# A change to a kernel

A Trainium2 kernel in raw Bass. Each change is traced through the code before it is run; then its result is given, and at the end why.

## The inputs

From the reference program:

~~~python
D_MODEL = 1024
BATCH = 1
SEQ = 256
DEPTH = 2
CHUNK = 64
N_A_LAYERS = max(1, DEPTH // 2)
N_B_LAYERS = DEPTH - N_A_LAYERS
N_HEADS = 16
HEAD_DIM = D_MODEL // N_HEADS
Q_BLOCK = 128
CONV_K = 31
N_EXPERTS = 16
N_GROUPS = 4
EXPERTS_PER_GROUP = N_EXPERTS // N_GROUPS
TOP_K = 2
D_EXPERT = D_MODEL
MOE_BLOCK = 256
ALPHA = (2.0 * DEPTH) ** 0.25
BETA = (8.0 * DEPTH) ** -0.25
LN_EPS = 1e-5
kernel_name = "yoco_conformer_fox_grouped_moe_deepnorm"
_drawn_inputs = setup_inputs
def setup_inputs(seed: int = 0) -> dict:
    key = jax.random.key(seed)
    ks = jax.random.split(key, 32)
    D, H, F, E = D_MODEL, N_HEADS, D_EXPERT, N_EXPERTS
    f32 = jnp.float32
    def nrm(i, shape, scale):
        return jax.random.normal(ks[i], shape, f32) * scale
    w_kvf = jnp.concatenate([
        nrm(20, (D, D), D ** -0.5),
        nrm(21, (D, D), BETA * D ** -0.5),
        nrm(22, (D, H), 0.1 * D ** -0.5)], axis=1)
    return {
        "x": nrm(0, (BATCH, SEQ, D), 1.0),
        "c": nrm(1, (BATCH, D), 1.0),
        "w_ada": nrm(2, (DEPTH, D, 6 * D), 0.1 * D ** -0.5),
        "b_ada": nrm(3, (DEPTH, 6 * D), 0.01),
        "ln_mix_g": 1.0 + nrm(4, (DEPTH, D), 0.02),
        "ln_mix_b": nrm(5, (DEPTH, D), 0.02),
        "ln_ffn_g": 1.0 + nrm(6, (DEPTH, D), 0.02),
        "ln_ffn_b": nrm(7, (DEPTH, D), 0.02),
        "w_pw1": nrm(8, (N_A_LAYERS, D, 2 * D), D ** -0.5),
        "b_pw1": nrm(9, (N_A_LAYERS, 2 * D), 0.01),
        "w_dw": nrm(10, (N_A_LAYERS, CONV_K, 1, D), CONV_K ** -0.5),
        "b_dw": nrm(11, (N_A_LAYERS, D), 0.01),
        "conv_ln_g": 1.0 + nrm(12, (N_A_LAYERS, D), 0.02),
        "conv_ln_b": nrm(13, (N_A_LAYERS, D), 0.02),
        "w_pw2": nrm(14, (N_A_LAYERS, D, D), BETA * D ** -0.5),
        "b_pw2": nrm(15, (N_A_LAYERS, D), 0.01),
        "w_ada_kv": nrm(16, (D, 2 * D), 0.1 * D ** -0.5),
        "b_ada_kv": nrm(17, (2 * D,), 0.01),
        "w_kvf": w_kvf,
        "b_f": 1.0 + 4.0 * jax.random.uniform(ks[23], (H,), f32),
        "w_q": nrm(24, (N_B_LAYERS, D, D), D ** -0.5),
        "w_o": nrm(25, (N_B_LAYERS, D, D), BETA * D ** -0.5),
        "router_w": nrm(26, (D, E), D ** -0.5),
        "router_b": nrm(27, (E,), 0.01),
        "w_gate": nrm(28, (DEPTH, E, D, F), D ** -0.5),
        "w_up": nrm(29, (DEPTH, E, D, F), D ** -0.5),
        "w_down": nrm(30, (DEPTH, E, F, D), BETA * F ** -0.5),
    }
def setup_inputs(seed=0):
    import zlib
    import numpy as np
    out = dict(_drawn_inputs(seed))
    spreads = {}
    factors = {'b_pw1': 3.617, 'conv_ln_g': 3.615, 'b_ada_kv': 4.046}
    for name, (base, spread) in spreads.items():
        noise = np.random.default_rng([zlib.crc32(name.encode()), seed]).standard_normal(out[name].shape)
        drawn = base * np.exp(spread * noise) if base else spread * noise
        out[name] = __import__('jax').numpy.asarray(drawn.astype(out[name].dtype))
    for name, factor in factors.items():
        out[name] = (out[name] * factor).astype(out[name].dtype)
    return out
~~~

## The kernel

This version passes the check below. Parts that the changes do not touch are left out, as marked.

~~~python
import collections
import math
from contextlib import ExitStack
import concourse.bass as bass
from concourse import mybir
F32 = mybir.dt.float32
I32 = mybir.dt.int32
ALU = mybir.AluOpType
ACT = mybir.ActivationFunctionType
AX = mybir.AxisListType
P = 128
BANK = 512
SLOTS = 32
STRIPS = 4
# ... lines 15 to 17 left out
def trunk_kernel(nc, x, c, w_ada, b_ada, ln_mix_g, ln_mix_b, ln_ffn_g, ln_ffn_b,
# ... lines 19 to 21 left out
    DEPTH, E, D, F = w_gate.shape
# ... lines 23 to 25 left out
    HD = D // HEADS
    GROUPS, PER = 4, 4
    TT = SEQ // P
    KD = D // P
    KH = KD // 2
    HALF = D // 2
    PAD = TAPS - 1
    ALPHA = (2.0 * DEPTH) ** 0.25
    assert (D, F, TT, HD, E, DEPTH) == (1024, 1024, 2, 64, GROUPS * PER, 2)
    QUART = D // STRIPS
    NC = QUART // P
    assert HALF == BANK and SLOTS * STRIPS == P
    ROW_BA, ROW_BB, ROW_BDW, ROW_LNG, ROW_LNB = range(TAPS, TAPS + 5)
# ... lines 39 to 59 left out
    home, earlier, visit, opens = [], [], [], {}
# ... lines 61 to 72 left out
        earlier.append(None if i in opens else last_in.get(s))
# ... lines 74 to 98 left out
    with ctx:
        def sb(name, shape, dt=F32):
            return ctx.enter_context(nc.sbuf_tensor(name, shape, dt))
        def sem(name):
            return ctx.enter_context(nc.semaphore(name))
# ... lines 104 to 106 left out
        xs = sb("xs", [P, TT, D])
        hs = sb("hs", [P, TT, D])
        work = sb("work", [P, 7168 + KD * SEQ])
        hT = work[:, 7168:7168 + KD * SEQ].rearrange("p (k t) -> p k t", k=KD)
        modv = [sb(f"modv{l}", [P, 3, BANK]) for l in range(DEPTH)]
# ... lines 112 to 120 left out
        before = sb("before", [P, P])
        upto = sb("upto", [P, P])
        ones = sb("ones", [P, P])
# ... lines 124 to 128 left out
        slots = sb("slots", [P, SLOTS])
        limits = sb("limits", [P, SEQ // SLOTS])
        ahead = sb("ahead", [P, E, E])
# ... lines 132 to 139 stand in the diff
        r_p = sb("r_p", [P, TT, E])
        r_rk = sb("r_rk", [P, 2 * GROUPS, PER])
        r_sel = sb("r_sel", [P, TT, E])
# ... lines 143 to 154 left out
        def part(n, **kw):
            a = work[:, at[0]:at[0] + n]
            at[0] += n
            return a.rearrange(kw["to"], **{k: v for k, v in kw.items() if k != "to"}) if kw else a
        Xg = part(QUART)
        XT = part(QUART, to="p (c s) -> p c s", c=NC)
        hh = part(QUART)
        MOST = SEQ // SLOTS
        hhT_all = part(MOST * QUART)
        hhT = part(QUART, to="p (c s) -> p c s", c=NC)
        yb = part(QUART)
        G = part(TT * SLOTS, to="p (t s) -> p t s", t=TT)
        GW = [part(TT * P, to="p (t r s) -> p t r s", t=TT, r=STRIPS) for _ in range(2)]
        GWT = part(SEQ)
        r_over = part(E * SEQ // SLOTS, to="p (e m) -> p e m", e=E)
        r_before = part(E * E, to="p (e f) -> p e f", e=E)
        r_hit = part(TT * E, to="p (t e) -> p t e", t=TT)
# ... lines 172 to 177 stand in the diff
        at[0] = 0
        U = part(KD * (SEQ + PAD + 1), to="p (k t) -> p k t", k=KD)
        CV = part(KD * SEQ, to="p (k t) -> p k t", k=KD)
        colrows = part(D)
        brow = part(D)
        SG = part(2 * SEQ, to="p (b t) -> p b t", b=2)
        crstd = part(SEQ)
        taps4 = CV[:, KD - 1, :].rearrange("p (g k m) -> p g k m", g=4, k=KD)
        at[0] = 0
        KT = part(KD * SEQ, to="p (k t) -> p k t", k=KD)
        QT = part(KD * SEQ, to="p (k t) -> p k t", k=KD)
        V = part(TT * D, to="p (t d) -> p t d", t=TT)
        fz = part(SEQ)
        fe = part(SEQ)
# ... lines 192 to 204 left out
        PS = ctx.enter_context(nc.psum_tensor("PS", [P, 8, BANK], F32))
        B_GATE, B_UP, B_Y, B_M = 4, 5, 6, 7
        gate_ps, up_ps, X_ps, XT_ps = (PS[:, b, 0:QUART] for b in (4, 5, 6, 7))
        hhT_ps, y_ps, GWT_ps = (PS[:, b, QUART:2 * QUART] for b in (4, 7, 6))
        def sums(t, s):
            at = QUART * (STRIPS * t + s) if STRIPS == 2 else BANK * s + QUART * t
            return PS[:, at // BANK, at % BANK:at % BANK + QUART]
# ... lines 212 to 237 left out
        col_done = sem("col_done")
        col_copied = sem("col_copied")
# ... lines 240 to 243 left out
        n_half = sem("n_half")
# ... lines 245 to 249 left out
        spread_used = sem("spread_used")
        h_ready = sem("h_ready")
# ... lines 252 to 262 left out
        cnorm_ready = sem("cnorm_ready")
        z_ready = sem("z_ready")
        y_ready = sem("y_ready")
# ... lines 266 to 272 stand in the diff
        logits_done = sem("logits_done")
        lmax_ready = sem("lmax_ready")
        lexp_ready = sem("lexp_ready")
# ... lines 276 to 296 left out
        down_done = sem("down_done")
# ... lines 298 to 301 left out
        late_on = sem("late_on")
        combined = sem("combined")
        counted = sem("counted")
# ... lines 305 to 310 stand in the diff
        v_copied = sem("v_copied")
        f_done = sem("f_done")
# ... lines 313 to 339 left out
        def shifted(n):
            tile = hT[:, :, :].rearrange("p k t -> p (k t)")
# ... lines 342 to 347 stand in the diff
            tile = hs[:, :, :].rearrange("p t d -> p (t d)")
            return tile[:, (i % 2) * D:(i % 2 + 1) * D].rearrange("p (g m c) -> p g m c", g=4, c=32)
        CONSTS = 26
        COLROWS = 16 * 5
# ... lines 352 to 358 stand in the diff
        block = ctx.enter_context(nc.Block())
        @block.sync
# ... lines 361 to 401 left out
        def _(pool):
            pool.memset(modv[0][:, :, :], 0.0).then_inc(mods_zeroed, 1)
            pool.memset(modv[1][:, :, :], 0.0).then_inc(mods_zeroed, 1)
# ... lines 405 to 409 left out
            pool.memset(ones[:, :], 1.0).then_inc(consts, 1)
# ... lines 411 to 443 left out
            for h in range(2):
                pool.dma_start(rw[:, KH * h:KH * (h + 1), :],
                              router_w[HALF * h:HALF * (h + 1), :].rearrange("(p k) e -> p k e", p=P)).then_inc(router_in, 16)
            pool.dma_start(rbias[:, :], router_b.rearrange("(o e) -> o e", o=1).to_broadcast([P, E])).then_inc(router_in, 16)
            for h in range(2):
                pool.dma_start(wf[:, KH * h:KH * (h + 1), :],
                              w_kvf[HALF * h:HALF * (h + 1), 2 * D:2 * D + HEADS].rearrange("(p k) e -> p k e", p=P)).then_inc(router_in, 16)
# ... lines 451 to 462 left out
            def affine(to, gain, offset, scale, shift):
                pool.tensor_tensor(acol[:, to, 0, :], lncol[:, :, gain], mcol[:, scale[0], scale[1], :], ALU.mult).then_inc(acol_part, 1)
                pool.tensor_tensor(acol[:, to, 1, :], lncol[:, :, offset], mcol[:, scale[0], scale[1], :], ALU.mult).then_inc(acol_part, 1)
                parts_made[0] += 2
                pool.wait_ge(acol_part, parts_made[0])
                pool.tensor_tensor(acol[:, to, 1, :], acol[:, to, 1, :], mcol[:, shift[0], shift[1], :], ALU.add).then_inc(acol_ready, 1)
# ... lines 469 to 486 left out
            pool.wait_ge(spread_used, SPREADS0)
# ... lines 488 to 493 left out
        def _(act):
# ... lines 495 to 498 left out
            for t in range(TT):
                act.dma_start(xs[:, t, :], x[0, t * P:(t + 1) * P, :]).then_inc(x_in, 16)
# ... lines 501 to 515 left out
            def copy_hT(scale, shift, ready=None):
                if ready is not None:
                    act.wait_ge(acol_ready, ready)
                for b in (0, 2):
                    act.wait_ge(h_turned, 4 * turned[0] + b + 1)
                    for k in (2 * b, 2 * b + 1):
                        last = act.activation(hT[:, k, :], PS[:, b, (k % 2) * SEQ:(k % 2 + 1) * SEQ], ACT.Identity,
                                              bias=shift[:, k:k + 1], scale=scale[:, k:k + 1])
# ... lines 524 to 526 left out
            def copy_cols(bank, groups):
                cols[0] += 1
                act.wait_ge(col_done, cols[0])
# ... lines 530 to 560 stand in the diff
                act.activation(parts[:, 0, :], PS[:, B_GATE, 0:SEQ], ACT.Copy).then_inc(parts_kept, 1)
                act.wait_ge(lmax_ready, l + 1)
                act.activation(r_ex[:, :, :], r_ex[:, :, :], ACT.Exp).then_inc(lexp_ready, 1)
                def take_x(n):
                    act.wait_ge(X_summed, n + l)
                    act.activation(Xg, X_ps, ACT.Copy).then_inc(X_copied, 1)
                def hidden_of(n, j):
                    act.wait_ge(gate_done, n)
                    act.activation(hh, gate_ps, ACT.Silu).then_inc(sil_ready, 1)
                    take_x(n + 1)
                    act.wait_ge(hh_turned, n)
                    act.activation(hhT_all[:, bass.ds(j * QUART, QUART)], hhT_ps, ACT.Copy).then_inc(hhT_kept, 1)
                def result_of(n, j):
# ... lines 574 to 587 stand in the diff
                        hidden_of(act.snap(n_act) + 1, j)
                        act.reg_add(n_act, n_act, 1)
                    with act.Fori(0, blocks) as j:
# ... lines 591 to 600 left out
            act.activation(colv[:, :, :], PS[:, 6, 0:KD * 40].rearrange("p (k r) -> p k r", r=40)[:, :, 0:NROWS],
                           ACT.Copy).then_inc(cols_copied, 1)
            def copy_taps():
                act.wait_ge(taps_spread, 1)
                spread4 = PS[:, 7, 0:4 * 64].rearrange("p (g k m) -> p g k m", g=4, k=KD)
                act.activation(taps4[:, :, :, 0:FOURS - 1], spread4[:, :, :, 0:FOURS - 1], ACT.Copy).then_inc(taps_copied, 1)
                act.activation(taps4[0:96, :, :, FOURS - 1:FOURS], spread4[0:96, :, :, FOURS - 1:FOURS],
                               ACT.Copy).then_inc(taps_copied, 1)
                act.activation(lncol[:, :, :], PS[:, 6, 384:384 + 8 * KD].rearrange("p (k r) -> p k r", r=8),
                               ACT.Copy).then_inc(lncol_copied, 1)
            act.wait_ge(cols_copied, 1)
            for f in range(KD):
# ... lines 613 to 615 left out
                act.activation(SG[:, f % 2, :], PS[:, f, SEQ:2 * SEQ], ACT.Sigmoid,
                               bias=colv[:, f, ROW_BB:ROW_BB + 1]).then_inc(sig_ready, 1)
                if f == 1:
                    copy_taps()
            def take_shifted(n):
# ... lines 621 to 623 left out
                act.activation(shifted(n), PS[:, 1 + n % 3, 0:SHIFTED], ACT.Copy).then_inc(shift_copied, 1)
            def take_conv(i):
                f = CONV_PE[i]
                act.wait_ge(shift_used, 4 * (i + 1))
                act.activation(CV[:, f, :], PS[:, f, 0:SEQ], ACT.Identity,
                               bias=colv[:, f, ROW_BDW:ROW_BDW + 1]).then_inc(conv_ready, 1)
# ... lines 630 to 639 left out
            act.activation(crstd, PS[:, 5, 0:SEQ], ACT.Sqrt, scale=1.0 / D, bias=eps[:, 0:1]).then_inc(csd_ready, 1)
            for k in range(KD):
                act.wait_ge(cnorm_ready, k + 1)
                act.activation(hT[:, k, :], CV[:, k, :], ACT.Silu, bias=colv[:, k, ROW_LNB:ROW_LNB + 1],
                               scale=colv[:, k, ROW_LNG:ROW_LNG + 1]).then_inc(z_ready, 1)
# ... lines 645 to 650 left out
            for b in range(4):
                act.wait_ge(k_done, 1)
                act.activation(KT[:, 2 * b:2 * b + 2, :], PS[:, b, :].rearrange("p (k t) -> p k t", k=2),
                               ACT.Copy).then_inc(k_copied, 1)
            act.wait_ge(fz_ready, 1)
            act.activation(fe[0:HEADS, :], fe[0:HEADS, :], ACT.Exp, scale=-1.0).then_inc(fe_ready, 1)
            act.wait_ge(fe_ready, 1)
            act.activation(fe[0:HEADS, :], fe[0:HEADS, :], ACT.Ln, bias=ones[0:HEADS, 0:1]).then_inc(fln_ready, 1)
            copy_hT(acol[:, OF_Q, 0, :], acol[:, OF_Q, 1, :], 3)
            def take_q(i):
                act.wait_ge(q_done, i + 1)
                act.activation(QT[:, i, :], PS[:, (i + 1) % 2, SEQ:2 * SEQ], ACT.Copy,
                               scale=float(HD) ** -0.5).then_inc(q_copied, 1)
# ... lines 664 to 674 left out
            def take_pT(i):
# ... lines 676 to 678 left out
                act.activation(PRT[1], PS[:, 3, 0:3 * P], ACT.Copy).then_inc(pT_copied, 1)
            def take_o(i):
                act.wait_ge(o_done, i + 1)
                act.activation(QT[:, i, :], PS[:, i % 2, 0:SEQ], ACT.Copy).then_inc(o_copied, 1)
# ... lines 683 to 690 left out
                    take_o(i - 2)
                if 1 <= i <= PAIRS:
                    take_pT(i - 1)
# ... lines 694 to 699 stand in the diff
                act.wait_ge(x_done, t + 1)
                act.dma_start(out[0, t * P:(t + 1) * P, :], xs[:, t, :]).then_inc(out_done, 16)
            act.wait_ge(out_done, 16 * TT)
        @block.tensor
        def _(pe):
# ... lines 705 to 731 left out
            spreads = [0]
            def spread_row(row, bank):
                n = spreads[0]
                if n >= 2:
                    pe.wait_ge(spread_used, n - 1)
                for i in range(2):
                    r, v = row(i)
                    last = pe.matmul(PS[:, bank + i, :], ones[r:r + 1, :], v, start=True, stop=True)
                    if i == 0:
# ... lines 741 to 746 stand in the diff
                        at = 16 * i + 4 * j
                        last = pe.matmul(PS[:, bank, at:at + 4], tile[:, g, j:BANK:4], ident[:, 0:P:32],
                                         start=True, stop=True, skip_group_check=True)
# ... lines 750 to 752 left out
            def spread_mod(tile, v, bank):
                def row(i):
                    q = 2 * (v % 2) + i
                    return 32 * q, tile[32 * q:32 * q + 1, v // 2, :]
                spread_row(row, bank)
            def spread_ln(r, bank):
                spread_row(lambda i: (32 * r, lnrows[32 * r:32 * r + 1, i * BANK:(i + 1) * BANK]), bank)
# ... lines 760 to 769 left out
            def turn_n(norms):
                pe.wait_ge(h_ready, norms)
                pe.wait_ge(n_half, norms)
# ... lines 773 to 794 left out
            def project_T(index, banks, done, between=()):
                for h in range(2):
                    arrived(index + h)
                    for kk in range(KH):
                        k = KH * h + kk
                        for f in range(KD):
                            last = pe.matmul(PS[:, banks + f // 2, (f % 2) * SEQ:(f % 2 + 1) * SEQ],
                                             quarter(index + h, kk, KH)[:, f * P:(f + 1) * P], hT[:, k, :],
                                             start=(k == 0 and f % 2 == 0), stop=(k == KD - 1),
                                             skip_group_check=True)
# ... lines 805 to 812 left out
            def moe(index, l):
# ... lines 814 to 839 left out
                pe.matmul(PS[:, B_M, 0:E], ones[:, :], r_sel[:, 1, :], start=False, stop=True).then_inc(pos_done, 1)
# ... lines 841 to 845 left out
                def sum_x(n):
                    pe.wait_ge(G_built, n + l)
                    for t in range(TT):
                        for q in range(STRIPS):
                            last = pe.matmul(X_ps[SLOTS * q:SLOTS * (q + 1), :], G[:, t, :],
                                             hs[:, t, q * QUART:(q + 1) * QUART], start=(t == 0),
                                             stop=(t == TT - 1), tile_position=(0, SLOTS * q),
                                             skip_group_check=True)
# ... lines 854 to 861 left out
                def strips(load, h, rows, dst, signal):
                    arrived(load + h)
                    for kk in range(KH):
                        q, cc = divmod(KH * h + kk, NC)
                        for s in range(STRIPS):
                            last = pe.matmul(dst[SLOTS * s:SLOTS * (s + 1), :], rows[:, cc, SLOTS * q:SLOTS * (q + 1)],
                                             quarter(load + h, kk, KH)[:, QUART * s:QUART * (s + 1)],
                                             start=(h == 0 and kk == 0), stop=(h == 1 and kk == KH - 1),
                                             tile_position=(0, SLOTS * s), skip_group_check=True)
# ... lines 871 to 883 left out
                def combine(n, closes=False):
                    pe.wait_ge(yb_copied, n)
                    pe.wait_ge(GWT_copied, n)
                    for t in range(TT):
                        for s in range(STRIPS):
                            last = pe.matmul(sums(t, s),
# ... lines 890 to 892 left out
                                      skip_group_check=True)
                            if closes and t == TT - 1:
                                last.then_inc(sums_done, 1)
# ... lines 896 to 907 left out
                def result_of(n, load):
                    turn_gw(n)
                    combine(n)
                    pe.wait_ge(hhT_copied, n)
                    pe.wait_ge(XT_copied, pe.snap(n_pe) + (l + 1))
# ... lines 913 to 918 stand in the diff
                    blocks = pe.value_load(blocks_i[0:1, e:e + 1], min_val=1, max_val=MOST)
                    with pe.Fori(0, blocks):
# ... lines 921 to 927 stand in the diff
                combine(pe.snap(m_pe) + 1, closes=True)
            n_pe = ctx.enter_context(pe.register("blocks_pe"))
# ... lines 930 to 936 left out
            turn_h(lambda t, k: by_chunk(xs[:, t, :])[:, k // KH, k % KH, :])
# ... lines 938 to 940 left out
            columns(5, ((modv[0], 0),))
# ... lines 942 to 947 left out
            for f in range(KD):
                if f == 2:
                    pe.wait_ge(cols_copied, 1)
                    pe.wait_ge(lnr_in, 16 * 4)
                    for k in range(KD):
                        pe.matmul(PS[:, 6, 384 + 8 * k:392 + 8 * k], by_chunk(brow[32:40, :])[:, k // KH, k % KH, :],
                                  ident[32:40, 32:40], start=True, stop=True, tile_position=(32, 0),
                                  skip_group_check=True)
                    for q in range(4):
                        for s in range(4):
                            of_shift = colv[:, :, s:TAPS:4]
                            last = pe.matmul(PS[32 * s:32 * s + 32, 7, 64 * q:64 * (q + 1)].rearrange("p (k m) -> p k m", k=KD)[:, :, 0:of_shift.shape[2]],
                                             ident[:, 32 * q:32 * q + 32], of_shift, start=True, stop=True,
                                             tile_position=(0, 32 * s), skip_group_check=True)
# ... lines 962 to 979 left out
            def shift_u(i):
                f = CONV_PE[i]
                pe.wait_ge(u_ready, f + 1)
                for q in range(4):
# ... lines 984 to 986 left out
                    for s in range(4):
                        last = pe.matmul(PS[32 * s:32 * s + 32, 1 + n % 3, 0:SHIFTED], ident[:, 32 * q:32 * q + 32],
                                         U[:, f, s:s + SHIFTED], start=True, stop=True, tile_position=(0, 32 * s),
                                         skip_group_check=True)
                    last.then_inc(u_shifted, 1)
            def conv_fours(i):
# ... lines 993 to 995 left out
                for m in range(FOURS):
                    for q in range(4):
                        last = pe.matmul(PS[32 * q:32 * q + 32, f, 0:SEQ], stacks(i)[:, q, m, :],
                                         shifted(4 * i + q)[:, 4 * m:4 * m + SEQ], start=(m == 0), stop=(m == FOURS - 1),
                                         tile_position=(0, 32 * q), skip_group_check=True)
# ... lines 1001 to 1014 left out
            for k in range(KD):
                pe.wait_ge(sq_ready, k + 1)
                last = pe.matmul(PS[:, 5, 0:SEQ], ones[:, :], hflat[:, k * SEQ:(k + 1) * SEQ],
# ... lines 1018 to 1024 left out
            for t in range(TT):
                for q in range(2):
                    last = pe.matmul(PS[:, 2 * t + q, :], ones[0:1, :], brow[0:1, q * BANK:(q + 1) * BANK],
                                     start=False, stop=True)
            last.then_inc(y_ready, 1)
# ... lines 1030 to 1040 stand in the diff
            h_there()
            def ffn_rows():
                pe.wait_ge(ada_added, 6)
                columns(4, ((modv[1], 1),))
# ... lines 1045 to 1048 left out
            pe.wait_ge(spread_used, SPREADS0)
# ... lines 1050 to 1080 left out
            for r in (0, HD):
                pe.matmul(PS[r:r + HEADS, 3, 0:P], ltok[:, 0, :], upto[:, :], start=True, stop=True,
                          tile_position=(0, r), skip_group_check=True)
                pe.matmul(PS[r:r + HEADS, 3, P:2 * P], ltok[:, 0, :], ones[:, :], start=True, stop=False,
                          tile_position=(0, r), skip_group_check=True)
                last = pe.matmul(PS[r:r + HEADS, 3, P:2 * P], ltok[:, 1, :], upto[:, :], start=False, stop=True,
                                 tile_position=(0, r), skip_group_check=True)
# ... lines 1088 to 1091 left out
            def scores(i):
# ... lines 1093 to 1095 left out
                for t in range(TT):
# ... lines 1097 to 1101 left out
                    for r in range(2):
                        h = slice(HD * r, HD * r + HD)
                        one = HD * r + 2 * i + r
                        last = pe.matmul(PS[:, 4 + 2 * (i % 2) + r, o:o + n], ident[h, one:one + 1].to_broadcast([HD, P]),
                                         nfc[h, 0:n], start=False, stop=True, tile_position=(HD * r, 0),
                                         skip_group_check=True)
# ... lines 1108 to 1119 left out
            def weigh(i):
# ... lines 1121 to 1124 left out
                for n in range(3):
                    t, k = (0, 1, 1)[n], (0, 0, 1)[n]
                    for r in range(2):
                        h = 2 * i + r
                        last = pe.matmul(PS[HD * r:HD * r + HD, i % 2, t * P:(t + 1) * P], V[:, k, h * HD:(h + 1) * HD],
                                         PRT[r][:, n * P:(n + 1) * P], start=(n != 2), stop=(n != 1),
                                         tile_position=(0, HD * r), skip_group_check=True)
# ... lines 1132 to 1142 left out
            project(L_WO, 0, y_ready, rows=QT)
            spread_mod(modv[1], 2, 4)
            ada(L_ADA1_G2, 6)
# ... lines 1146 to 1153 stand in the diff
        def _(dve):
            chain = [0]
            def link(ins):
                chain[0] += 1
                ins.then_inc(dchain, 1)
                dve.wait_ge(dchain, chain[0])
            turned, adas, spreads, norms, ys = [0], [0], [0], [0], [0]
            def copy_hT(scale, shift, ready=None):
# ... lines 1162 to 1170 left out
            def add_ada(tile, g, bank):
                adas[0] += 1
                dve.wait_ge(ada_done, adas[0])
                dve.scalar_tensor_tensor(out=tile[:, g, :], in0=tile[:, g, :], scalar=plus1[:, g:g + 1],
                                         in1=PS[:, bank, :], op0=ALU.add, op1=ALU.add).then_inc(ada_added, 1)
            def spread_banks(b):
                dve.wait_ge(spread, spreads[0] + 1)
                spreads[0] += 1
                return PS[:, b:b + 2, :].rearrange("p b n -> p (b n)")
            def with_row(bank, dst, src, op, done=None):
                row = spread_banks(bank)
                for t in range(TT):
                    last = dve.tensor_tensor(dst(t), src(t), row if done is not None else by_chunk(row), op)
                    if done is not None:
                        last.then_inc(done, 1)
                if done is None:
                    last.then_inc(spread_used, 1)
                    dve.wait_ge(spread_used, spreads[0])
            def keep_x(banks):
                x_of = lambda t: by_chunk(xs[:, t, :])
# ... lines 1191 to 1226 stand in the diff
                for t in range(TT):
                    last = dve.tensor_tensor(xs[:, t, :], xs[:, t, :], row, ALU.mult)
                last.then_inc(spread_used, 1)
                dve.wait_ge(spread_used, spreads[0])
                with_row(4, lambda t: xs[:, t, :], lambda t: xs[:, t, :], ALU.add, done)
            def ranks(rank, values, rows):
                n = values.shape[-1]
                mine = values.unsqueeze(3).to_broadcast([P, rows, n, n])
                others = values.unsqueeze(2).to_broadcast([P, rows, n, n])
                dve.tensor_tensor(r_gt[:, 0:rows], others, mine, ALU.is_gt)
                link(dve.tensor_tensor(r_ge[:, 0:rows], others, mine, ALU.is_ge))
                link(dve.tensor_tensor(r_ge[:, 0:rows], r_ge[:, 0:rows],
                                       lower[:, :, :].unsqueeze(1).to_broadcast([P, rows, n, n]), ALU.mult))
                link(dve.tensor_tensor(r_ge[:, 0:rows], r_ge[:, 0:rows], r_gt[:, 0:rows], ALU.max))
                link(dve.tensor_reduce(rank, r_ge[:, 0:rows], AX.X, ALU.add))
            def moe(l):
# ... lines 1243 to 1248 left out
                dve.tensor_tensor(r_ex[:, :, :], r_p[:, :, :], r_s[:, :].unsqueeze(2).to_broadcast([P, TT, E]),
                                  ALU.subtract).then_inc(lmax_ready, 1)
# ... lines 1251 to 1264 left out
                dve.tensor_tensor(selg, selg, gb, ALU.mult).then_inc(sel_ready, 1)
# ... lines 1266 to 1270 left out
                if l == 0:
                    dve.memset(yb, 0.0).then_inc(none_pending, 1)
                dve.wait_ge(none_pending, 2 + l)
                if l == 0:
                    dve.sem_inc(yb_copied, 1)
# ... lines 1276 to 1292 left out
                dve.tensor_reduce(place[1][:, :], r_pos[:, :, :], AX.X, ALU.add).then_inc(counted, 1)
                dve.wait_ge(counted, COUNTED * l + 3)
                dve.tensor_tensor(place[1][:, :], place[1][:, :], place[0][:, :], ALU.subtract).then_inc(counted, 1)
# ... lines 1296 to 1306 left out
                def build_GW(n):
# ... lines 1308 to 1314 left out
                    dve.tensor_tensor(GW[0], GW[0], GW[1], ALU.add).then_inc(GW_built, 1)
                def take_xT(n):
# ... lines 1317 to 1320 left out
                    dve.tensor_tensor(to, XT_ps.rearrange("p (c q s) -> p c q s", c=NC, q=STRIPS), over[0], ALU.mult).then_inc(XT_begun, 1)
                    dve.wait_ge(XT_begun, n + l)
                    dve.tensor_tensor(to, to, over[1], ALU.add).then_inc(XT_copied, 1)
                def hidden_of(n):
                    for i in range(2):
                        last = dve.tensor_scalar(place[i][:, :], place[i][:, :], float(SLOTS), None, ALU.subtract)
# ... lines 1327 to 1331 left out
                    dve.tensor_tensor(hh, hh, up_ps, ALU.mult).then_inc(hh_ready, 1)
                    take_xT(n + 1)
                def result_of(n):
                    for i in range(2):
                        last = dve.tensor_scalar(late[i][:, :], late[i][:, :], float(SLOTS), None, ALU.subtract)
                    last.then_inc(late_on, 1)
                    dve.wait_ge(GW_turned, n)
                    dve.wait_ge(combined, n)
# ... lines 1340 to 1345 stand in the diff
                dve.tensor_tensor(r_hit[:, :, :], r_pos[:, :, :],
                                  place[0][:, :].unsqueeze(2).to_broadcast([P, TT, E]), ALU.is_equal).then_inc(weighed, 1)
                dve.wait_ge(weighed, WEIGHED * l + 1)
                dve.tensor_tensor(r_hit[:, :, :], r_hit[:, :, :], r_wn[:, :, :], ALU.mult).then_inc(weighed, 1)
                dve.wait_ge(weighed, WEIGHED * l + 2)
                dve.tensor_reduce(share[0][:, :], r_hit[:, :, :], AX.X, ALU.add).then_inc(weighed, 1)
                dve.tensor_tensor(r_wn[:, :, :], r_wn[:, :, :], r_hit[:, :, :], ALU.subtract).then_inc(weighed, 1)
                dve.wait_ge(weighed, WEIGHED * l + 4)
                dve.tensor_reduce(share[1][:, :], r_wn[:, :, :], AX.X, ALU.add).then_inc(weighed, 1)
# ... lines 1355 to 1382 left out
            for step, f, *taps in DVE_STEPS:
                if step == "u":
                    dve.wait_ge(sig_ready, f + 1)
                    dve.scalar_tensor_tensor(out=U[:, f, PAD:PAD + SEQ], in0=PS[:, f, 0:SEQ],
                                             scalar=colv[:, f, ROW_BA:ROW_BA + 1], in1=SG[:, f % 2, :],
                                             op0=ALU.add, op1=ALU.mult).then_inc(u_ready, 1)
                    continue
                first, count = taps
                first = (first,) if isinstance(first, int) else first
                for i in range(count):
                    for fc, j0 in zip(f, first):
# ... lines 1394 to 1398 left out
                        else:
                            dve.wait_ge(dchain, tap_done[fc])
                            ins = dve.scalar_tensor_tensor(out=CV[:, fc, :], in0=U[:, fc, j:j + SEQ],
# ... lines 1402 to 1414 left out
            for k in range(KD):
                dve.scalar_tensor_tensor(out=CV[:, k, :], in0=PS[:, 4, 0:SEQ], scalar=-1.0 / D, in1=CV[:, k, :],
                                         op0=ALU.mult, op1=ALU.add).then_inc(cen_ready, 1)
# ... lines 1418 to 1420 left out
            for k in range(KD):
                dve.tensor_tensor(CV[:, k, :], CV[:, k, :], crstd, ALU.mult).then_inc(cnorm_ready, 1)
# ... lines 1423 to 1429 left out
            for t in range(TT):
                for q in range(2):
                    dve.wait_ge(v_done, 1)
                    dve.tensor_copy(V[:, t, q * BANK:(q + 1) * BANK], PS[:, 4 + 2 * t + q, :]).then_inc(v_copied, 1)
# ... lines 1434 to 1438 left out
            dve.scalar_tensor_tensor(out=fl[0:HEADS, :], in0=fz[0:HEADS, :], scalar=0.0, in1=fe[0:HEADS, :],
                                     op0=ALU.min, op1=ALU.subtract).then_inc(logf_ready, 1)
# ... lines 1441 to 1500 left out
~~~

## The check

Each version is built for the chip and then run in the instruction-level simulator with its race detector on. The run must end, and the outputs must be finite and agree with the reference within bounds. A version can fail by a data race, a semaphore race, a deadlock, NaN or inf, wrong values, a read of memory that it has not written, or a refusal by the build. The simulator fills memory that was never written with NaN and refuses most reads of bytes that still belong to an earlier tile.

## Change 1, to the kernel above

~~~diff
--- before.py
+++ after.py
@@ -132,8 +132,8 @@
         plus1 = sb("plus1", [P, 3])
         lower = sb("lower", [P, PER, PER])
         eps = sb("eps", [P, 1])
-        negm = sb("negm", [P, 1])
-        stats = sb("stats", [P, TT, 2, 6])
+        negm = sb("negm", [P, TT])
+        stats = sb("stats", [P, TT, STRIPS, 6])
         mv = sb("mv", [P, TT, 2])
         rstd = sb("rstd", [P, TT])
         r_ex = sb("r_ex", [P, TT, E])
@@ -172,6 +172,7 @@
         r_pos = part(TT * E, to="p (t e) -> p t e", t=TT)
         r_ge = part(2 * GROUPS * PER * PER, to="p (r i j) -> p r i j", i=PER, j=PER)
         r_gt = part(2 * GROUPS * PER * PER, to="p (r i j) -> p r i j", i=PER, j=PER)
+        g2b = part(QUART)
         assert at[0] <= 7168 + KD * SEQ - EXTRA * KH * D
         spare = work[:, 7168 + KD * SEQ - KH * D:7168 + KD * SEQ]
         parts = work[:, 0:2 * SEQ].rearrange("p (b t) -> p b t", b=2)
@@ -266,7 +267,7 @@
         y_read = sem("y_read")
         ln_var = sem("ln_var")
         ln_sd = sem("ln_sd")
-        sums_zeroed = sem("sums_zeroed")
+        sums_begun = sem("sums_begun")
         logits_parted = sem("logits_parted")
         parts_copied = sem("parts_copied")
         parts_kept = sem("parts_kept")
@@ -305,6 +306,8 @@
         weighed = sem("weighed")
         sums_done = sem("sums_done")
         yb_copied = sem("yb_copied")
+        g2_spread = sem("g2_spread")
+        g2_kept = sem("g2_kept")
         k_done = sem("k_done")
         k_copied = sem("k_copied")
         v_done = sem("v_done")
@@ -342,6 +345,12 @@
             return tile[:, (n % SHIFTS) * SHIFTED:(n % SHIFTS + 1) * SHIFTED]
         def by_chunk(a):
             return a.rearrange("s (h p k) -> s h k p", h=2, k=KH)
+        def sums_chunks(t, h):
+            tile = PS[:, 2 * h:2 * h + 2, QUART * t:QUART * (t + 1)]
+            return tile.rearrange("s b (p k) -> s b p k", k=KH)
+        def hs_chunks(t, h):
+            tile = hs[:, t, h * HALF:(h + 1) * HALF]
+            return tile.rearrange("s (k b p) -> s b p k", b=2, k=KH)
         def chunks(tile, t):
             return tile[:, t, :].rearrange("s (h k p) -> s h k p", h=2, k=KH)
         def stacks(i):
@@ -352,7 +361,7 @@
         LATER = 16 * 9
         ROUTER = 16 * 6
         ROWS = 16 * 4
-        SPREADS0 = 6
+        SPREADS0 = 5
         MIX_G, MIX_B, FFN_G, FFN_B = 0, 2, 4, 6
         OF_FFN0, OF_KV, OF_Q, OF_FFN1 = range(4)
         COUNTED, WEIGHED = 4, 7
@@ -530,31 +539,34 @@
                 first, n = groups[0], len(groups)
                 act.activation(mcol[:, first:first + n, :, :].rearrange("p g v k -> p (g v k)").rearrange("p (g q j) -> p g j q", g=n, q=4),
                                PS[:, bank, 0:16 * n].rearrange("p (g j q) -> p g j q", g=n, q=4), ACT.Copy).then_inc(col_copied, 1)
+            def keep_g2(l):
+                act.wait_ge(g2_spread, l + 1)
+                act.activation(g2b, PS[:, (7, 6)[l], BANK - QUART:BANK], ACT.Copy).then_inc(g2_kept, 1)
             norms = [0]
             def layer_norm_root(groups=None):
                 l, of_moe = divmod(norms[0] // TT, 2)
-                if of_moe:
-                    act.wait_ge(sums_done, STRIPS * (l + 1))
-                else:
+                if not of_moe:
                     act.wait_ge(y_ready, l + 1)
-                for t in range(TT):
-                    if of_moe:
-                        if STRIPS == 4:
-                            y, dst = PS[:, 0:STRIPS, QUART * t:QUART * (t + 1)], hs[:, t, :].rearrange("p (b n) -> p b n", b=STRIPS)
-                        else:
-                            y, dst = PS[:, 2 * t:2 * t + 2, :].rearrange("p b n -> p (b n)"), hs[:, t, :]
-                    else:
-                        y, dst = PS[:, 2 * t:2 * t + 2, :].rearrange("p b n -> p (b n)"), hs[:, t, :]
-                    act.activation(dst, y, ACT.Copy).then_inc(y_read, 1)
+                    for t in range(TT):
+                        act.activation(hs[:, t, :], PS[:, 2 * t:2 * t + 2, :].rearrange("p b n -> p (b n)"),
+                                       ACT.Copy).then_inc(y_read, 1)
                 if groups is not None:
                     copy_cols(7, groups)
+                if norms[0] == 0:
+                    keep_g2(0)
                 for t in range(TT):
                     act.wait_ge(ln_var, norms[0] + 1)
                     act.activation(rstd[:, t:t + 1], mv[:, t, 1:2], ACT.Sqrt, bias=eps[:, 0:1]).then_inc(ln_sd, 1)
                     norms[0] += 1
                 if norms[0] < 2 * TT * DEPTH:
                     act.wait_ge(shift_ready, norms[0] // TT)
-                    act.activation(chunks(hs, 1), by_chunk(xs[:, 1, :]), ACT.Identity, bias=negm[:, 0:1],
+                    if of_moe:
+                        for t in range(TT):
+                            last = act.activation(hs_chunks(t, 1), sums_chunks(t, 1), ACT.Identity, bias=negm[:, t:t + 1],
+                                                  scale=rstd[:, t:t + 1])
+                        last.then_inc(n_half, 1)
+                        return
+                    act.activation(chunks(hs, 1), by_chunk(xs[:, 1, :]), ACT.Identity, bias=negm[:, 1:2],
                                    scale=rstd[:, 1:2]).then_inc(n_half, 1)
             def moe(l):
                 act.wait_ge(logits_parted, 2 * l + 1)
@@ -574,14 +586,12 @@
                     act.wait_ge(hhT_kept, n + 1)
                     act.activation(hhT.rearrange("p c s -> p (c s)"), hhT_all[:, bass.ds(j * QUART, QUART)],
                                    ACT.Copy).then_inc(hhT_copied, 1)
-                    act.wait_ge(down_done, n)
-                    act.activation(yb, y_ps, ACT.Copy).then_inc(yb_copied, 1)
                 act.wait_ge(routed, l + 1)
                 take_x(act.snap(n_act) + 1)
-                act.wait_ge(spread_used, (3, 9)[l])
+                act.wait_ge(spread_used, (3, 8)[l])
                 for b in range(4):
-                    act.activation(PS[:, b, :], ones[:, 0:1].to_broadcast([P, BANK]), ACT.Copy,
-                                   scale=0.0).then_inc(sums_zeroed, 1)
+                    act.activation(PS[:, b, :].rearrange("p (t n) -> p t n", t=TT), xs[:, :, b * QUART:(b + 1) * QUART],
+                                   ACT.Copy, scale=ALPHA).then_inc(sums_begun, 1)
                 for e in range(E):
                     blocks = act.value_load(blocks_i[0:1, e:e + 1], min_val=1, max_val=MOST)
                     with act.Fori(0, blocks) as j:
@@ -694,6 +704,7 @@
             layer_norm_root()
             copy_cols(7, (6,))
             copy_hT(acol[:, OF_FFN1, 0, :], acol[:, OF_FFN1, 1, :], 4)
+            keep_g2(1)
             moe(1)
             layer_norm_root()
             for t in range(TT):
@@ -741,6 +752,13 @@
                         behind(last)
                 last.then_inc(spread, 1)
                 spreads[0] += 1
+            def spread_g2(tile, l):
+                for q in range(STRIPS):
+                    r, first = 64 + 32 * (q // 2), QUART * (q % 2)
+                    last = pe.matmul(PS[32 * q:32 * q + 32, (7, 6)[l], BANK - QUART:BANK], ones[r:r + 1, 0:32],
+                                     tile[r:r + 1, 2, first:first + QUART], start=True, stop=True,
+                                     tile_position=(r, 32 * q), skip_group_check=True)
+                last.then_inc(g2_spread, 1)
             def columns(bank, tiles):
                 for i, (tile, g) in enumerate(tiles):
                     for j in range(4):
@@ -913,6 +931,7 @@
                     strips(load + 4, 0, hhT, y_ps, down_half)
                     strips(load + 4, 1, hhT, y_ps, down_done)
                 pe.wait_ge(routed, l + 1)
+                pe.wait_ge(g2_kept, l + 1)
                 sum_x(pe.snap(n_pe) + 1)
                 turn_x(pe.snap(n_pe) + 1)
                 for e in range(E):
@@ -921,7 +940,7 @@
                         hidden_of(pe.snap(n_pe) + 1, index + 6 * e)
                         pe.reg_add(n_pe, n_pe, 1)
                     if e == 0:
-                        pe.wait_ge(sums_zeroed, 4 * (l + 1))
+                        pe.wait_ge(sums_begun, 4 * (l + 1))
                     with pe.Fori(0, blocks):
                         result_of(pe.snap(m_pe) + 1, index + 6 * e)
                         pe.reg_add(m_pe, m_pe, 1)
@@ -1030,11 +1049,11 @@
             pe.wait_ge(ada_added, 3)
             spread_mod(modv[0], 2, 4)
             columns(7, ((modv[0], 1), (modv[0], 2)))
+            spread_g2(modv[0], 0)
             ada(L_ADAKV, 6)
             turn_n(1)
             pe.wait_ge(ada_added, 4)
             moe(L_MOE0, 0)
-            spread_mod(modv[0], 5, 4)
             columns(7, ((modkv, 0), (modv[1], 0)))
             ada(L_ADA1_G1, 6)
             turn_n(2)
@@ -1146,8 +1165,8 @@
             pe.wait_ge(ada_added, 7)
             columns(7, ((modv[1], 2),))
             turn_n(3)
+            spread_g2(modv[1], 1)
             moe(L_MOE1, 1)
-            spread_mod(modv[1], 5, 4)
             spread_ln(2, 6)
             spread_ln(3, 4)
         @block.vector
@@ -1191,36 +1210,52 @@
                 with_row(banks[0], x_of, lambda t: chunks(hs, t), ALU.mult)
                 with_row(banks[1], x_of, x_of, ALU.add)
             def close_sublayer(ada_next=None, done=None):
+                l, of_moe = divmod(ys[0], 2)
                 ys[0] += 1
-                row = spread_banks(4)
-                for t in range(TT):
-                    dve.wait_ge(y_read, 2 * (ys[0] - 1) + t + 1)
-                    last = dve.tensor_tensor(hs[:, t, :], hs[:, t, :], row, ALU.mult)
-                last.then_inc(spread_used, 1)
-                dve.wait_ge(spread_used, spreads[0])
-                for t in range(TT):
-                    last = dve.scalar_tensor_tensor(out=xs[:, t, :], in0=xs[:, t, :], scalar=ALPHA, in1=hs[:, t, :],
-                                                    op0=ALU.mult, op1=ALU.add)
+                parts_of = STRIPS if of_moe else 2
+                if of_moe:
+                    dve.wait_ge(sums_done, STRIPS * (l + 1))
+                    for t in range(TT):
+                        for q in range(STRIPS):
+                            last = dve.bn_stats(stats[:, t, q, :], sums(t, q))
+                else:
+                    row = spread_banks(4)
+                    for t in range(TT):
+                        dve.wait_ge(y_read, TT * l + t + 1)
+                        last = dve.tensor_tensor(hs[:, t, :], hs[:, t, :], row, ALU.mult)
+                    last.then_inc(spread_used, 1)
+                    dve.wait_ge(spread_used, spreads[0])
+                    for t in range(TT):
+                        last = dve.scalar_tensor_tensor(out=xs[:, t, :], in0=xs[:, t, :], scalar=ALPHA, in1=hs[:, t, :],
+                                                        op0=ALU.mult, op1=ALU.add)
+                    link(last)
+                    for t in range(TT):
+                        for q in range(2):
+                            last = dve.bn_stats(stats[:, t, q, :], xs[:, t, q * BANK:(q + 1) * BANK])
                 link(last)
                 for t in range(TT):
-                    for q in range(2):
-                        last = dve.bn_stats(stats[:, t, q, :], xs[:, t, q * BANK:(q + 1) * BANK])
-                link(last)
-                for t in range(TT):
-                    dve.bn_aggr(mv[:, t, :], stats[:, t, :, :].rearrange("p q s -> p (q s)")).then_inc(ln_var, 1)
+                    dve.bn_aggr(mv[:, t, :], stats[:, t, 0:parts_of, :].rearrange("p q s -> p (q s)")).then_inc(ln_var, 1)
                 norms[0] += 2
                 dve.wait_ge(ln_sd, norms[0])
                 link(dve.reciprocal(rstd[:, :], rstd[:, :]))
                 if done is None:
-                    dve.scalar_tensor_tensor(out=negm[:, 0:1], in0=mv[:, 1, 0:1], scalar=-1.0, in1=rstd[:, 1:2],
+                    dve.scalar_tensor_tensor(out=negm[:, :], in0=mv[:, :, 0], scalar=-1.0, in1=rstd[:, :],
                                              op0=ALU.mult, op1=ALU.mult).then_inc(shift_ready, 1)
+                    if of_moe:
+                        for t in range(TT):
+                            last = dve.tensor_scalar(hs_chunks(t, 0), sums_chunks(t, 0), mv[:, t, 0:1], rstd[:, t:t + 1],
+                                                     ALU.subtract, ALU.mult)
+                        last.then_inc(h_ready, 1)
+                        add_ada(*ada_next, 6)
+                        return
                     dve.tensor_scalar(chunks(hs, 0), by_chunk(xs[:, 0, :]), mv[:, 0, 0:1], rstd[:, 0:1],
                                       ALU.subtract, ALU.mult).then_inc(h_ready, 1)
                     if ada_next is not None:
                         add_ada(*ada_next, 6)
                     return
                 for t in range(TT):
-                    last = dve.tensor_scalar(xs[:, t, :], xs[:, t, :], mv[:, t, 0:1], rstd[:, t:t + 1],
+                    last = dve.tensor_scalar(xs[:, t, :].rearrange("p (b n) -> p b n", b=STRIPS),
+                                             PS[:, 0:STRIPS, QUART * t:QUART * (t + 1)], mv[:, t, 0:1], rstd[:, t:t + 1],
                                              ALU.subtract, ALU.mult)
                 link(last)
                 row = spread_banks(6)
@@ -1340,6 +1375,8 @@
                     dve.tensor_copy(GWT, GWT_ps).then_inc(GWT_copied, 1)
                     dve.wait_ge(late_on, n)
                     build_GW(n + 1)
+                    dve.wait_ge(down_done, n)
+                    dve.tensor_tensor(yb, y_ps, g2b, ALU.mult).then_inc(yb_copied, 1)
                 build_G(dve.snap(n_dve) + 1)
                 if l == 0:
                     add_ada(modv[1], 0, B_Y)
~~~

### Trace

1. The hunks, in order.
 - `negm` becomes [P,2] and `stats` becomes [P,2,4,6].
 - `g2b`, 256 floats, is added at the end of the MoE part of `work`.
 - `sums_zeroed` becomes `sums_begun`. `g2_spread` and `g2_kept` are new.
 - `sums_chunks` and `hs_chunks` are new views. `SPREADS0` goes from 6 to 5.
 - ACT gains `keep_g2` (bank 7, then bank 6). The MoE norm no longer copies the sums.
 - ACT loses the `yb` copy. Banks 0-3 are seeded with ALPHA*x instead of 0, and the wait (3, 9) becomes (3, 8).
 - PE gains `spread_g2` and the wait on `g2_kept`, and loses both `spread_mod(..., 5, 4)`.
 - DVE `close_sublayer` reads the MoE sums from PSUM. DVE `result_of` writes `yb = y_ps * g2b`.

2. Space for `g2b`. The printed parts are Xg, XT and hh 768, hhT_all 2048, hhT 256, yb 256, G 64, GW 512, GWT 256, r_over 128, r_before 256, r_hit 32, r_pos 32, and r_ge with r_gt 256. They sum to 4864, and g2b ends at 5120. `spare` begins at 7168+2048-4096 = 5120. The starting offset and `EXTRA` are left out; with 0 and 1 it fits exactly.

3. Who used those bytes before? In layer 0, floats 4864-5119 lie in `colrows` (4344-5367), which is consumed for `colv` long before `y_ready`. In layer 1 they lie in `V` (4096-6143), last read by `weigh`, before the output projection that ACT awaits as `y_ready`. Both close.

4. Is the gate row right? `spread_mod(tile, 5, ..)` reads rows 64 and 96 at index 2. `spread_g2` has q=0 row 64 columns 0-255, q=1 row 64 columns 256-511, q=2 row 96 columns 0-255, q=3 row 96 columns 256-511. Output quadrant q holds D columns 256q onward, matching `y_ps` rows `SLOTS*s`. Each output has 32 partitions and tile position `(r, 32*q)`, which matches its starts. The row tiles share a bank but never a quadrant. The values are right.

5. Bank 7 in layer 0. `columns(7, ...)` is followed at once by `spread_g2(modv[0], 0)`, which writes columns 256-511 of bank 7. ACT `copy_cols(7, groups)` reads columns 0-31 of that bank after `col_done`. Can they overlap? The bytes differ, but the Trainium skill's PSUM page makes a collision a matter of bank × quadrant. The tail of `columns` (lines 750 to 752) is left out, so a wait on `col_copied` may be there. ACT also makes two 1024-wide copies of y first. This stays a possible bank conflict and is not established.

6. Bank 6 in layer 1. `spread_g2` comes after `ada_added` 7, so the earlier ADA result there has been read. `g2_kept` 2 precedes `sum_x` and `turn_x`. Closed for the printed uses.

7. The `yb` handoff. DVE waits `down_done >= n`, writes `yb`, and raises `yb_copied` to n+1. PE `combine(n)` precedes the down strips of n, and the matmuls complete in order, so the old `yb` has been read. The first value comes from `sem_inc(yb_copied, 1)`. No cycle appears. ACT hhT copying for n does not wait on the new `yb`.

8. Can PE overwrite bank 7 while DVE reads `y_ps`? The next `turn_x` follows `sum_x`, which waits `G_built`. That comes from DVE after the `yb` instruction in its FIFO. Repeated results are gated by `combine` waiting `yb_copied`. The closing combine also needs the last `yb_copied`. Closed.

9. Spread counts. Layer 0 has the mix gate and two LN rows, giving 3. The two FFN LN rows give 5. Layer 1's gate and two rows give 8. `SPREADS0=5` and `(3, 8)` agree. At 3 and 8 the second `with_row` of `keep_x` has finished `xs`, so the ALPHA*x seed reads final values.

10. Norm on the sums. `sums(t, s)` is bank s, columns 256t onward, the same layout as the seed view. `sums_chunks(t,h)` maps b,p,k to D index 512h+256b+4p+k. `hs_chunks` places it at 512h+128k+64b+p, which matches `by_chunk` into `chunks`. The four 256-wide `bn_stats` have equal counts. DVE takes banks 0-1 and ACT takes 2-3 after `shift_ready`. `h_ready` and `n_half` protect them from the next turn. Closed.

11. The seed itself. ACT writes `PS[:, b, :]` with `scale=ALPHA`, and PE then adds `combine`. The old seed was 0.0. The Trainium skill's PSUM page states that ScalarE writes neither set nor clear has_written, that a matmul without first_mm overwrites where the bit is clear, and that the only seed safe either way is 0. Which state do banks 0-3 have?
 - `project` for y and its bias matmuls fill the banks before the norm, but these are not the last writes.
 - `turn_n(1)` and `turn_n(3)` then turn h into banks 0-3. `copy_hT` reads bank b as two k chunks of `SEQ`, each from two token tiles, so four 128-column blocks per bank.
 - Nothing printed between the turn and the seed writes those banks from PE; `spread_g2` writes banks 7 and 6 only.

12. What do the turns leave? Their flags are in left-out lines. Independent blocks elsewhere carry `start=True` each: `columns`, the `brow` turns, the taps and `shift_u`. With that flag on each block, the fourth block clears the whole bank and sets only its own 128 columns. The first `combine` (its flag line is also left out, but zeroing implies `start=False`) then overwrites ALPHA*x in the other 384 columns. In layer 0 that first combine uses `yb` set to 0.0, so those columns become 0. Were only the first block of each bank `start=True`, all 512 bits would stay set and the seed would survive.

13. Does any changed line set the bits after the turn? `sums_begun` comes from ACT only, and PE merely waits on it. No matmul with `start=True` puts the seed down. The new code depends on a bit state that the old zero seed did not need. A lost residual would leave finite sums of only (1 + g2) times the expert output, and LN would normalize them to clearly different values.

14. Ranking. The nonzero ScalarE seed under accumulating matmuls is the riskiest access, and no printed line protects it; its result would be finite wrong values. The bank 7 neighbour of step 5 is a timing-dependent second. Handoffs, counts and layout close. The unseen turn flags leave real room for a pass, but the forecast is wrong values.

Verdict before the run: it gives wrong values (chance of passing: 42 in 100).

### Result

The version failed with a data race.

~~~text
PsumBankConflict: PSUM bank conflict (core 0): Activation READ(PS) and the earlier PE WRITE(PS) both use PSUM bank 7, partitions 0-31, and nothing orders them: the earlier instruction is PE instruction #483 and engine Activation is only synchronized with PE instructions through #482.
Prior Instruction I-4174 :  PE Matmult out=[dt.float32@PS_set+3840:[[4096, 32], [1, 256]]] in=[dt.float32@modv0_set+99328:[[1536, 1], [1, 256]], dt.float32@ones_set+8192:[[128, 1], [1, 32]]] start_tensor_calc=True stop_tensor_calc=True tile_size=(32, 32) tile_position=(64, 0) 
Current Instruction I-1518 : ACT Activation wait:S[col_done]>=2 out=[dt.float32@mcol_set+16:[[112, 128], [16, 2], [1, 4], [4, 4]]] in=[dt.float32@PS_set+3584:[[4096, 128], [1, 32]], 0, 1, 0] func=ActivationFunctionType.Copy  update:S[col_copied]++1
~~~

## Trying a fix

Step 5 found this conflict. PE #483 is `spread_g2(modv[0], 0)`'s first matmul, at 3840 (bank 7, column 256); ACT's `copy_cols` reads from 3584 after `col_done` 2, PE #482. PE must await that copy, its `col_copied` 2; `keep_g2(0)` keeps its place.

~~~diff
--- before.py
+++ after.py
@@ -1050,4 +1050,5 @@
             spread_mod(modv[0], 2, 4)
             columns(7, ((modv[0], 1), (modv[0], 2)))
+            pe.wait_ge(col_copied, 2)
             spread_g2(modv[0], 0)
             ada(L_ADAKV, 6)
~~~

The copy's own increment now precedes every `spread_g2` write of layer 0. ACT needs only `y_ready` and `col_done` to reach that copy, both raised before PE waits, so no cycle forms. Layer 1 uses bank 6. The seed's written-bits remain the main risk, but the wait on `spread_used` before seeding makes it likely that full-width LN rows pass through banks 0-3 and leave their bits set. A pass is likelier than not. Chance of passing: 76 in 100.

The patched version failed with a data race.

~~~text
RaceCondition: Single-core race (core 0)
WRITE(work) without proper synchronization with prior op WRITE(work) which is Activation instruction #122, but this WRITE is only synchronized with Activation instructions through #119.
Prior Instruction I-1841 : ACT Activation out=[dt.float32@work_set+2816:[[9216, 128], [1, 256]]] in=[dt.float32@work_set:R[Activation_tmp_1839][[9216, 128], [1, 256]], 0, 1, 0] func=ActivationFunctionType.Copy  update:S[hhT_copied]++1
Current Instruction I-1841 : ACT Activation out=[dt.float32@work_set+2816:[[9216, 128], [1, 256]]] in=[dt.float32@work_set:R[Activation_tmp_1839][[9216, 128], [1, 256]], 0, 1, 0] func=ActivationFunctionType.Copy  update:S[hhT_copied]++1
~~~

### A second try, on top of the first

The bank 7 conflict is gone; another fault that it hid now shows. Both instructions are I-1841: ACT's copy into `hhT`, at float 2816 (`Xg`, `XT`, `hh` 768, `hhT_all` 2048). The later turn is synchronized only through Activation #119, while the earlier write is #122. The change removed `act.wait_ge(down_done, n)` with the `yb` copy. That wait also showed ACT that PE had taken `hhT_copied` n and finished reading `hhT` in `strips`. The loop now waits only on `hhT_kept`, which ACT's own earlier copies of `hidden_of` raise, so copy n+1 may overwrite `hhT` before the down strips of n have read it. DVE's new wait orders DVE alone. ACT needs its own wait back; the `yb` multiply stays on DVE.

~~~diff
--- before.py
+++ after.py
@@ -587,4 +587,5 @@
                     act.activation(hhT.rearrange("p c s -> p (c s)"), hhT_all[:, bass.ds(j * QUART, QUART)],
                                    ACT.Copy).then_inc(hhT_copied, 1)
+                    act.wait_ge(down_done, n)
                 act.wait_ge(routed, l + 1)
                 take_x(act.snap(n_act) + 1)
~~~

Waiting for `down_done` n after each copy orders the next `hhT` write behind both the previous write and PE's reads, as before the change. PE reaches `down_done` with inputs from DVE and the copy just made, and DVE's wait for the same count needs nothing later from ACT, so no cycle appears. The bank 7 handoff holds by `G_built` and `yb_copied`, as in step 8. The seed's dependence on written-bits is still untested, and wrong values are the main remaining way to fail. Chance of passing: 80 in 100.

The patched version passed the check.

The pass confirms both waits together in the simulator; it was not run on a chip. The first wait was run alone and removed the bank conflict; the second was not tried without the first. They cure both races and keep the change. PE gives up going on during the `mcol` copy, and ACT waits during `strips` again, as before the change. The first try's "PE must await that copy" is false: `spread_g2` could instead precede `columns`, whose `col_done` would then cover both. Its forecast about LN rows guessed at left-out lines.

## Why change 1 failed

The deciding rule is on the Trainium skill's PSUM page: two engines on one bank × quadrant at the same time collide whatever the address in it. On a chip an overlap raises an error and can corrupt the read, so harm is real when the two meet in time. In the original kernel the row went through `spread_mod(modv[0], 5, 4)`, into banks 4 and 5 and after the MoE.

For the second fault, a buffer may be rewritten only after its reader has finished. The message names only the two writes of `hhT`; that `strips` may still read the first follows from the printed code.

The trace in hindsight. Step 5 found the bank pair, then left it as "possible", and step 14 called it "timing-dependent second". ACT's two earlier wide copies give no order against PE. The printed `copy_cols` waits only for `col_done`, and `g2_spread` is awaited only later, in `keep_g2`. A checker of orderings needs no actual overlap in time.

Steps 11 to 13 put the seed first on assumed flags for the turns. The patched version keeps the ALPHA*x seed and passes, so in the simulator, which follows the written-bits, the seed survives: the forecast of lost columns was wrong. The turn flags themselves stay unprinted, and the run does not show which matmul left the bits set.

Step 7 noted that ACT's hhT copy does not wait on the new `yb`, yet found no harm. It asked who still reads `yb` and left `hhT` out. The fault needs an expert with two or more blocks: between experts, ACT's `gate_done` wait comes from PE work issued after the earlier strips. So step 14's statement that the handoffs close is false too.

To carry over. When a new matmul is put into a PSUM bank × quadrant that another engine reads, check that the two are ordered, even if the columns differ: either the reader's wait covers the new matmul, or the matmul waits for the reader. When a drain moves to another engine, list every buffer that its removed wait also protected.
